# A change to a kernel

A Trainium2 kernel in raw Bass. Each change is traced through the code before it is run; then its result is given, and at the end why.

## The inputs

From the reference program:

~~~python
D_MODEL = 1024
BATCH = 1
SEQ = 512
DEPTH = 1
MEM_LEN = 256
RET_HEADS = 4
RET_HEAD_DIM = 128
RET_WIDTH = RET_HEADS * RET_HEAD_DIM
DIFF_HEADS = 4
DIFF_HALF_DIM = 64
DIFF_V_DIM = 2 * DIFF_HALF_DIM
DIFF_WIDTH = DIFF_HEADS * DIFF_V_DIM
MIX_WIDTH = RET_WIDTH + DIFF_WIDTH
IN_COLS = 4 * RET_WIDTH + 3 * DIFF_WIDTH
MEM_HEADS = 4
MEM_HEAD_DIM = D_MODEL // MEM_HEADS
D_FF = 2816
CHUNK = 128
Q_BLOCK = 128
EPS = 1e-6
NEG_BIG = -1e30
NEG_INF = -1e30
BIG = 1e30
NSA_HEADS = 16
NSA_GROUPS = 4
NSA_HPG = NSA_HEADS // NSA_GROUPS
NSA_DH = 64
NSA_SCALE = NSA_DH ** -0.5
CMP_BLOCK = 32
CMP_STRIDE = 16
CMP_HIDDEN = 128
SEL_BLOCK = 64
SEL_TOPK = 16
N_LOCAL_FORCED = 2
WINDOW = 512
SEL_QBLOCK = 32
WIN_QBLOCK = 128
ML_HEADS = 4
ML_DH = 128
ML_CHUNK = 64
CONV_WIDTH = 4
MEM_DH = 128
MEM_SCALE = MEM_DH ** -0.5
D_FF_2 = -(-8 * D_MODEL // (3 * 256)) * 256
N_BRANCH = 3
NSA_Q = NSA_HEADS * NSA_DH
NSA_KV = NSA_GROUPS * NSA_DH
ML_W = ML_HEADS * ML_DH
def setup_inputs(seed=0):
    out = dict(first_inputs(seed))
    for name, value in second_inputs(seed + 1).items():
        if name != "x":
            out[name + "_2"] = value
    return out
def setup_inputs(seed=0):
    import zlib
    import numpy as np
    out = dict(_drawn_inputs(seed))
    spreads = {}
    factors = {'norm_ffn1': 3.304,
     'ret_norm': 5.545,
     'diff_q_norm': 4.184,
     'diff_k_norm': 4.155,
     'diff_norm': 3.497,
     'norm_mem_q': 8.0,
     'norm_mem_kv': 8.0,
     'mem_q_norm': 8.0,
     'mem_k_norm': 8.0,
     'norm_ffn2': 6.054,
     'cmp_pe_k_2': 64.0,
     'ml_conv_b_2': 28.545,
     'g_mem_2': 5.377,
     'cmp_w1_k_2': 5.018,
     'cmp_w2_k_2': 5.064,
     'cmp_pe_v_2': 8.0,
     'ml_head_g_2': 8.0}
    for name, (base, spread) in spreads.items():
        noise = np.random.default_rng([zlib.crc32(name.encode()), seed]).standard_normal(out[name].shape)
        drawn = base * np.exp(spread * noise) if base else spread * noise
        out[name] = __import__('jax').numpy.asarray(drawn.astype(out[name].dtype))
    for name, factor in factors.items():
        out[name] = (out[name] * factor).astype(out[name].dtype)
    return out
~~~

## The kernel

This version passes the check below. Parts that the changes do not touch are left out, as marked.

~~~python
from contextlib import ExitStack, contextmanager
import numpy as np
import concourse.bass as bass
from concourse import mybir
F32 = mybir.dt.float32
F32R = mybir.dt.float32r
ACT = mybir.ActivationFunctionType
ALU = mybir.AluOpType
AX = mybir.AxisListType
P = 128
D = 1024
T = 512
M = 256
KD = D // P
TT = T // P
# ... lines 16 to 21 left out
CMP_L, CMP_S, CMP_N = 32, 16, 31
# ... lines 23 to 37 left out
NPAR = C_PE + CMP_L
K_ID, K_ONE, K_BLK = 0, 128, 256
# ... lines 40 to 46 left out
NORM = dict(stats=1, free3=1, rcp=1, roots=1, spreads=1, h32s=KD, hhis=KD, hlos=KD)
# ... lines 48 to 50 left out
RESCALE = dict(stats=1, free3=1, rcp=1, roots=1, spreads=1, xs=KD, squares=KD, taken=KD - 1)
# ... lines 52 to 57 left out
ADD_Z = dict(stats=1, free3=1, rcp=1, roots=1, spreads=1, dve=KD, xs=KD, squares=KD, taken=KD - 1)
ADD_Z_LAST = dict(stats=1, free3=1, rcp=1, roots=1, spreads=1, dve=KD, xs=KD)
MEM_NORM = dict(stats=1, free3=1, rcp=1, rinv=1, mems=1)
MIX = dict(products=36, splits=36, highs=36, free0=8, free1=8, free2=7, free3=2, free4=25, free5=25, free6=17, free7=9,
           strips=4, decays=4, scores=48, stats=17, spreads=16, sqs=16, rcp=16, rinv=16, normed=16, negmax=16, exps=32,
           dve=71, probs=16, turned=16, outs=8, gated=3, cats=4, hhis=KD, hlos=KD, plows=3, xs=8, squares=KD, sums=KD - 1,
# ... lines 64 to 66 left out
KV1 = dict(products=16, pieces=2, free0=2, free1=2, free2=2, free3=2, free4=1, free5=1, free6=1, free7=1, sqs=1, rcp=1, rinv=1,
           turned=1, dve=2)
MEMA = dict(products=16, splits=16, highs=16, free0=4, free1=4, free2=4, free4=4, free5=4, free6=8, free7=4, stats=4,
            spreads=4, sqs=4, rcp=4, rinv=4, normed=4, scores=8, negmax=8, dve=20, probs=8, turned=8, outs=8, hhis=KD,
            hlos=KD, plows=3, xs=8, squares=KD, sums=KD - 1, cleared=1)
CMP = dict(products=4, splits=4, highs=4, free0=2, free1=2, dve=2, acts=2, stats=2, free3=2, turned=2, free6=2)
STEPS = 16 * GROUPS
QUARTERS = STEPS // 4
NSA = dict(products=16, splits=16, highs=16, free0=7, free1=7, free2=9, free3=STEPS, free4=STEPS + GROUPS,
           free5=STEPS + GROUPS, free6=STEPS, free7=5, twins=GROUPS, cscores=2 * GROUPS, cmps=GROUPS, cexps=GROUPS,
           cprobs=GROUPS, cturned=GROUPS, scores=2 * STEPS, exps=2 * STEPS, probs=2 * STEPS, turned=2 * STEPS, outs=8,
# ... lines 78 to 82 left out
GATES = dict(outs=1, free7=1, gates=1, acts=5, free2=1, dve=4, stats=2, free3=2, turned=1, free6=1)
SPREAD = dict(scores=8, free4=4, free5=4)
ML = dict(products=4, splits=4, highs=4, free0=2, free1=1, free2=1, heads=1, dve=15, convs=2, exps=4, scores=4, free4=2,
          free5=2, outs=1, turned=1, free6=1, free7=1, sqs=1, stats=1, free3=1, rcp=1, rinv=1, cats=1)
KV2 = dict(products=8, free0=1, free1=1, free4=1, free5=1)
MEM2 = dict(products=4, splits=4, highs=4, free0=2, free1=2, scores=8, free4=4, free5=4, negmax=8, dve=16, probs=8,
            turned=8, free6=8, outs=4, free7=4)
# ... lines 90 to 108 left out
    def at(self, name, more=0):
        value = self.base.get(name, 0) + more
        if self.turn is not None and self.events.get(name, 0):
            value = self.turn * self.events[name] + value
        return value
# ... lines 114 to 126 left out
def build(nc, xT, memT, mem2T, par, con, tab, headtab, w8, w7, w4, gatew, cmpw1, cmpw2, outT):
    with ExitStack() as ctx:
# ... lines 129 to 134 left out
        bank = [ctx.enter_context(nc.psum_tensor(f"bank{b}", [P, 512], F32)) for b in range(8)]
# ... lines 136 to 169 left out
        w1c = big[:, :].rearrange("p (l h) -> p l h", l=CMP_L)
# ... lines 171 to 177 left out
        kvc = hid[:, 8:13, :]
# ... lines 179 to 185 left out
        rows = hid[:, 18:22, :]
# ... lines 187 to 199 left out
        ident, ones, blocks64 = consts[:, K_ID:K_ID + P], consts[:, K_ONE:K_ONE + P], consts[:, K_BLK:K_BLK + P]
# ... lines 201 to 228 left out
        products = sem("panel_products")
        stats = sem("sums_over_partitions")
        scores = sem("scores_made")
        turned = sem("probs_turned")
# ... lines 233 to 266 left out
        splits = sem("panels_split")
# ... lines 268 to 271 left out
        def _(sp):
# ... lines 273 to 371 left out
            done = TOTAL["xs"] - KD
            for k in range(KD):
                sp.wait_ge(xs, done + k + 1)
# ... lines 375 to 377 left out
        def _(pool):
            n = Counts()
            pool.memset(nought, 0.0)
            def clear_sum(stat):
                pool.wait_ge(stats, n.at("stats", stat))
# ... lines 383 to 402 left out
            def split_turns(turns, events, panels, last=None, between=None):
                with n.turns(pool, turns, events) as i:
                    for nth, j in enumerate(panels):
                        split(nth, j, "act" if last is None else last[nth] if nth < 2 else panels[nth - 2] + 1)
                        if nth == 1 and between is not None:
                            between(i)
# ... lines 409 to 474 left out
            pool.wait_ge(stats, n.at("stats"))
# ... lines 476 to 495 left out
        def _(pe):
# ... lines 497 to 509 left out
            def h_panel(nth, out, stationary_tokens=False, ready=None, between=None, moving=(hhi, hlo),
                        kt=KD, start=True, stop=True):
                high, low = (parts[nth % 2][:, c, :, :] for c in range(2))
                mhi, mlo = moving
                pe.wait_ge(splits, n.at("splits", nth + 1))
                if stationary_tokens:
                    for t in range(TT):
                        tokens = slice(t * P, (t + 1) * P)
                        if t >= 1 and between is not None:
                            between(t)
                        for k in range(KD):
                            pe.matmul(out(t), mhi[:, k, tokens], high[:, k, :], start=(k == 0), stop=False)
                            pe.matmul(out(t), mhi[:, k, tokens], low[:, k, :], start=False, stop=False)
                            mm = pe.matmul(out(t), mlo[:, k, tokens], high[:, k, :], start=False, stop=(k == KD - 1))
                else:
                    for k in range(kt):
                        if ready is not None:
                            pe.wait_ge(hhis, ready - kt + k + 1)
                        pe.matmul(out, high[:, k, :], mhi[:, k, :], start=(start and k == 0), stop=False)
                        pe.matmul(out, low[:, k, :], mhi[:, k, :], start=False, stop=False)
                    if between is not None:
                        between()
                    for k in range(kt):
                        if ready is not None:
                            pe.wait_ge(hlos, ready - kt + k + 1)
                        mm = pe.matmul(out, high[:, k, :], mlo[:, k, :], start=False, stop=(stop and k == kt - 1))
                mm.then_inc(products, 1)
            def emptied(b, more=0):
                pe.wait_ge(free[b], n.at(f"free{b}", more))
            def stat(k, matrix, *sources):
# ... lines 540 to 544 left out
                mm.then_inc(stats, 1)
# ... lines 546 to 548 left out
            def norm_columns():
# ... lines 550 to 558 left out
                mm.then_inc(stats, 1)
            def tile_columns(k, freed=0):
# ... lines 561 to 566 left out
                mm.then_inc(taken if k < KD - 1 else stats, 1)
# ... lines 568 to 572 left out
            def norm_spread():
                pe.wait_ge(roots, n.at("roots", 1))
                for t in range(TT):
                    mm = pe.transpose(bank[3][:, t * P:(t + 1) * P], root_ms[:, t:t + 1].to_broadcast([P, P]), ident)
# ... lines 577 to 580 left out
            def ffn(memory=False):
# ... lines 582 to 584 left out
                with n.turns(pe, KF // 2, FFN_UP):
                    for u in range(2):
                        emptied(0, u)
                        h_panel(2 * u, bank[0][:, :], ready=h_done if u == 0 else None)
                        emptied(1, u)
                        h_panel(2 * u + 1, bank[1][:, :])
# ... lines 591 to 593 left out
                for c, k in enumerate(CHUNKS):
                    for m in range(KD):
                        if c == 0:
                            emptied(m)
                        h_panel(c * KD + m, bank[m][:, :], ready=None if m else n.at("hlos", sum(CHUNKS[:c + 1])),
                                moving=stores[c % 2], kt=k, start=(c == 0), stop=(c == len(CHUNKS) - 1))
                n.past(FFN_DOWN)
            def out_product(events):
                for m in range(KD):
# ... lines 603 to 608 left out
                    h_panel(m, bank[m % 2][:, :], ready=None if m else n.at("hlos", KD))
# ... lines 610 to 616 left out
            def turn_probs(k, tile, source, p):
                pe.wait_ge(probs, n.at("probs", p))
                emptied(6, k)
                for b in range(tile):
                    mm = pe.transpose(bank[6][:, b * P:(b + 1) * P], source[:, b * P:(b + 1) * P], ident)
                mm.then_inc(turned, 1)
# ... lines 623 to 661 left out
            for h in range(HEADS):
                for c in range(2):
                    for t in range(MT):
                        mm = pe.transpose(bank[h][:, c * M + t * P:c * M + (t + 1) * P],
                                          km[:, 2 * (h // 2) + t, (2 * (h % 2) + c) * P:(2 * (h % 2) + c + 1) * P], ident)
            mm.then_inc(turned, 1)
# ... lines 668 to 671 left out
            def values(p, banks, ready=None):
                q, (high, low) = p % 4, (parts[p % 2][:, c, :, :] for c in range(2))
                pe.wait_ge(splits, n.at("splits", p + 1))
                for t in range(TT):
                    tokens = slice(t * P, (t + 1) * P)
# ... lines 677 to 685 left out
                for t in range(TT):
                    tokens = slice(t * P, (t + 1) * P)
# ... lines 688 to 708 left out
            def column_sums(v, matrix=ones[:, 0:1]):
# ... lines 710 to 716 left out
                mm.then_inc(stats, 1)
            def spread(v, w=1):
                pe.wait_ge(rinvs, n.at("rinv", v + 1))
                for t in range(TT):
                    r = rinv[:, t * P:(t + 1) * P] if w == 2 else root_ms[:, t:t + 1].to_broadcast([P, P])
                    mm = pe.transpose(bank[3][:, t * P:(t + 1) * P], r, ident)
# ... lines 723 to 739 left out
            def paired_scores(i, row):
                if row == 0:
                    pe.wait_ge(normed, n.at("normed", NORM_K[i] + 1))
                for m in range(2):
                    half = slice(64 * m, 64 * m + 64)
                    emptied(4 + m, 1 + 6 * i + row)
                    pe.matmul(bank[4 + m][:, 0:(row + 1) * P], qs[half, 0, row * P:(row + 1) * P],
                              ks[half, 0, 0:(row + 1) * P], start=True, stop=True).then_inc(scores, 1)
            def turn_row(i, row):
                pe.wait_ge(probs, n.at("probs", 4 * i + row + 1))
                emptied(6, 1 + 4 * i + row)
                for b in range(row + 1):
                    mm = pe.transpose(bank[6][:, b * P:(b + 1) * P], o_sb[:, row % 2, b * P:(b + 1) * P], ident)
                mm.then_inc(turned, 1)
# ... lines 754 to 766 left out
            pe.matmul(bank[3][:, 0:2], ones[0:64, :], lprod[0:64, :], start=True, stop=True).then_inc(stats, 1)
# ... lines 768 to 904 left out
            def query_sums(h):
# ... lines 906 to 911 left out
                mm.then_inc(stats, 1)
# ... lines 913 to 921 left out
            def turn_pair(h, pair):
                pe.wait_ge(probs, n.at("probs", 2 * h + pair + 1))
                emptied(6, 2 * h + pair)
                for j in range(MT):
                    for s in range(2):
                        mm = pe.transpose(bank[6][:, j * M + s * P:j * M + (s + 1) * P],
                                          exm[2 * pair + s][:, j * P:(j + 1) * P], ident)
                mm.then_inc(turned, 1)
# ... lines 930 to 966 left out
            query(1, 0, 24)
            for h in range(HEADS - 1):
                a, b = 2 * h + 2, 2 * h + 3
                query(a, 0, 3)
                query_sums(h)
                query(a, 3, 9)
                spread(h)
                query(a, 9, 15)
                memory_scores(h, 0)
                query(a, 15, 19)
                memory_scores(h, 1)
                query(a, 19, 24)
                query(b, 0, 6)
                turn_pair(h, 0)
                query(b, 6, 14)
                turn_pair(h, 1)
                query(b, 14, 20)
                memory_out(h, 0)
                memory_out(h, 1)
                query(b, 20, 24)
            h = HEADS - 1
            query_sums(h)
            finished(8, 0, 3)
            spread(h)
            finished(8, 3, 6)
            memory_scores(h, 0)
            finished(9, 0, 2)
            memory_scores(h, 1)
            finished(9, 2, 5)
            turn_pair(h, 0)
            finished(9, 5, 6)
            finished(8, 0, 6, True)
            turn_pair(h, 1)
            finished(9, 0, 6, True)
            memory_out(h, 0)
            memory_out(h, 1)
            last_pair(8)
            last_pair(9)
            for p in range(10, 16):
                query(p, 0, 24)
            n.past(MEMA)
            norm()
            n.past(NORM)
            ffn(True)
            def second_keys(h, a=0, b=KD):
                if a == 0:
                    pe.wait_ge(loaded[h], 16 * n.at(f"loads{h}", 1))
                    if h == 0:
                        pe.wait_ge(mems, n.at("mems"))
                    if h % 2 == 0:
                        emptied(h // 2)
                for k in range(a, b):
                    mm = pe.matmul(bank[h // 2][:, h % 2 * M:(h % 2 + 1) * M], slot[h][:, k, :], memh[:, k, :],
                                   start=(k == 0), stop=(k == KD - 1))
                if b == KD:
                    mm.then_inc(products, 1)
            def second_values(q):
                pe.wait_ge(loaded[q], 16 * n.at(f"loads{q}", 2))
                for t in range(MT):
                    if q == 0:
                        emptied(4 + t)
                    out = bank[4 + t][:, :].rearrange("p (h c) -> p h c", h=HEADS)
                    for j in range(2):
                        mm = pe.matmul(out, memh[:, 2 * q + j, t * P:(t + 1) * P], slot[q][:, j::2, :],
                                       start=(q == 0 and j == 0), stop=(q == 3 and j == 1))
                mm.then_inc(products, 1)
            second_keys(0)
            norm_columns()
            second_keys(1)
            norm_spread()
            for k in range(KD):
                second_keys(2 + k // 4, 2 * (k % 4), 2 * (k % 4) + 2)
                tile_columns(k, RESCALE["free3"])
            second_values(0)
            n.past(RESCALE)
            norm_spread()
            n.past(NORM)
            for q in range(1, 4):
                second_values(q)
            n.past(KV2)
# ... lines 1047 to 1068 stand in the diff
                mm = pe.matmul(bank[3][0:4, t * P:T], lf[:, 1, t, :], tables[:, K_CUM:K_CUM + T - t * P],
                               start=(t == 0), stop=(t == TT - 1))
            mm.then_inc(stats, 1)
            emptied(6)
            for t in range(TT):
                pe.matmul(bank[6][0:4, t * P:T], lf[:, 2, t, :], tables[:, K_CUM:K_CUM + T - t * P],
                          start=(t == 0), stop=False)
            for t in range(TT):
# ... lines 1077 to 1102 stand in the diff
            for g in range(GROUPS):
                mm = pe.matmul(bank[6][:, 64 * g:64 * (g + 1)], hidv[:, g, :, :].rearrange("p a b -> p (a b)"),
                               w2[:, P:P + 64], start=True, stop=True)
            mm.then_inc(turned, 1)
            n.past(CMP)
            def sparse_panel(c, a, b):
                p, out = c if c < 3 else c + 4, bank[c % 2][:, :]
                high, low = (parts[p % 2][:, part, :, :] for part in range(2))
                if a == 0:
                    pe.wait_ge(splits, n.at("splits", p + 1))
                    emptied(c % 2, earlier(c))
                for m in range(a, b):
                    k = m // 2 if m < 16 else m - 16
                    mm = pe.matmul(out, (low if m < 16 and m % 2 else high)[:, k, :], (hhi if m < 16 else hlo)[:, k, :],
                                   start=(m == 0), stop=(m == 23))
                if b == 24:
                    mm.then_inc(products, 1)
            def sparse_values(q, a, b):
                high, low = (parts[(3 + q) % 2][:, part, :, :] for part in range(2))
                if a == 0:
                    pe.wait_ge(splits, n.at("splits", 3 + q + 1))
                for m in range(a, b):
                    t, j = (m // 4, m // 2 % 2) if m < 16 else ((m - 16) // 2, m % 2)
                    at = (0, 1, 2, 7)[t]
                    if q == 0 and m < 16 and m % 4 == 0:
                        emptied(at, (2, 1, 0, 0)[t])
                    out = bank[at][:, :].rearrange("p (h c) -> p h c", h=GROUPS)
                    mm = pe.matmul(out, (hhi if m < 16 else hlo)[:, 2 * q + j, t * P:(t + 1) * P],
                                   (low if m < 16 and m % 2 else high)[:, j::2, :],
                                   start=(q == 0 and m < 16 and m % 4 == 0), stop=(q == 3 and m >= 16 and j == 1))
                if b == 24:
                    mm.then_inc(products, 1)
            def woven(first, count, piece):
                while count:
                    p, a = divmod(first, 24)
                    b = min(24, a + count)
                    piece(p, a, b)
                    first, count = first + b - a, count - (b - a)
            def compressed_scores(g):
                for odd in range(2):
                    emptied((3 * g + odd) % 2, earlier(3 * g + odd) + 1)
                    emptied(4 + odd, 17 * g)
                if g == 0:
                    emptied(3)
                for t in range(TT):
                    for pair in range(2):
                        for odd in range(2):
                            half, at = slice(64 * odd, 64 * odd + 64), (2 * t + pair) * 32
                            mm = pe.matmul(bank[4 + odd][:, at:at + CMP_N], q_of[g][half, pair, t * P:(t + 1) * P],
                                           kc_of[half, g, :], start=True, stop=True)
                            if t == TT - 1 and pair == 1:
                                mm.then_inc(cscores, 1)
            def turn_compressed(g):
                pe.wait_ge(cprobs, n.at("cprobs", g + 1))
                emptied(2, 1 + 2 * g)
                for t in range(TT):
                    mm = pe.transpose(bank[2][:, t * P:(t + 1) * P], ssum[:, t * P:(t + 1) * P], ident)
                mm.then_inc(cturned, 1)
            def sparse_scores(s):
                g, pair, br, row = s // 16, s // 8 % 2, s // 4 % 2, s % 4
                if s % 16 == 0:
                    pe.wait_ge(twins, 32 * n.at("twins", g + 1))
                for odd in range(2):
                    half = slice(64 * odd, 64 * odd + 64)
                    emptied(4 + odd, 17 * g + 1 + s % 16)
                    pe.matmul(bank[4 + odd][:, 0:(row + 1) * P], q_of[g][half, pair, row * P:(row + 1) * P],
                              k_of[g][half, br, 0:(row + 1) * P], start=True, stop=True).then_inc(scores, 1)
            def turn_sparse(s):
                pe.wait_ge(probs, n.at("probs", 2 * s + 2))
                for odd in range(2):
                    emptied((6, 3)[odd], s)
                    for b in range(s % 4 + 1):
                        mm = pe.transpose(bank[(6, 3)[odd]][:, b * P:(b + 1) * P],
                                          exs[(2 * s + odd) % 4][:, b * P:(b + 1) * P], ident)
                    mm.then_inc(turned, 1)
            def sparse_out(c):
                g, pair, br = c // 4, c // 2 % 2, c % 2
                out = bank[(7, 2)[pair]]
                emptied(6, 4 * c + 4)
                emptied(3, 4 * c + 4)
# ... lines 1183 to 1224 left out
            for s in range(8):
                scores_of(s, [ident[0:4, s % 4:s % 4 + 1].to_broadcast([4, P])],
                          [rows[0:4, 1 if s < 4 else 3, :]], T)
# ... lines 1228 to 1231 left out
            def mlstm_turn(tails):
                emptied(0)
                h_panel(0, bank[0][:, :])
                emptied(1)
                h_panel(1, bank[1][:, :], between=tails[0])
                emptied(2)
                h_panel(2, lambda t: bank[2][:, t * P:(t + 1) * P], True)
                emptied(0, 1)
                h_panel(3, bank[0][:, :])
# ... lines 1241 to 1256 left out
                mm.then_inc(turned, 1)
# ... lines 1258 to 1313 left out
            with n.turns(pe, KD, MERGE):
                for j, (k0, kt) in enumerate(((0, 8), (8, 4), (12, 4))):
                    emptied(0, j)
                    h_panel(j, bank[0][:, :])
# ... lines 1318 to 1329 left out
        def _(act):
# ... lines 1331 to 1349 left out
            def column_root():
# ... lines 1351 to 1353 left out
                copy(rinv[:, :], bank[3][:, :], 3)
            def head_square(k, half, source, read):
                act.wait_ge(stats, n.at("stats", read))
                act.activation(sqh[:, half, 0:source.shape[1]], source, ACT.Square).then_inc(sqs, 1)
            def copy(out, source, b, scale=1.0):
                act.activation(out, source, ACT.Copy, scale=scale).then_inc(free[b], 1)
# ... lines 1360 to 1379 left out
            def z_square(k):
                act.wait_ge(products, n.at("products", k + 1))
                square(k, k % 2, bank[k % 2][:, :])
                copy(hid[:, k, :], bank[k % 2][:, :], k % 2)
# ... lines 1384 to 1414 left out
            def z_square_down(m):
                act.wait_ge(products, n.at("products", DOWN - KD + m + 1))
                square(m, m % 2, bank[m][:, :])
                copy(big8[:, m, :], bank[m][:, :], m)
# ... lines 1419 to 1456 left out
            def place_turned(k, i, blocks):
                act.wait_ge(turned, n.at("turned", k + 1))
                copy(PT[:, 0:blocks, i * P:(i + 1) * P],
# ... lines 1460 to 1478 left out
            for f in range(2):
                for t in range(MT):
                    b, at = 2 * f + t, 4 * f + 2 * t
                    act.activation(km[:, b, 0:M], bank[b][:, 0:M], ACT.Copy, scale=root_ms[:, at:at + 1])
                    copy(km[:, b, M:2 * M], bank[b][:, M:2 * M], b, root_ms[:, at + 1:at + 2])
            act.wait_ge(turned, n.at("turned", 1))
            for h in range(HEADS):
                copy(km[:, h, :], bank[h][:, :], h)
            act.wait_ge(products, n.at("products", 16))
            for f in range(2):
                for t in range(MT):
                    copy(vm[:, t, f * 512:(f + 1) * 512], bank[4 + 2 * f + t][:, :], 4 + 2 * f + t)
            n.past(KV1)
            def head_squares(v, b, out, gain):
                if v >= 2:
                    act.wait_ge(stats, n.at("stats", v))
                act.activation(sqh[:, v % 2, :], bank[b][:, :], ACT.Square).then_inc(sqs, 1)
                copy(out, bank[b][:, :], b, gain)
# ... lines 1497 to 1503 left out
            def row_exponentials(i, row):
                act.wait_ge(negmaxs, n.at("negmax", 4 * i + row + 1))
                for m in range(2):
                    a, width = 2 * (row % 2) + m, (row + 1) * P
# ... lines 1508 to 1523 left out
            act.wait_ge(stats, n.at("stats", 1))
            act.activation(le, bank[3][:, 0:2], ACT.Exp).then_inc(free[3], 1)
            act.wait_ge(products, n.at("products", 8))
            for t in range(TT):
                copy(vd[:, t, :], bank[4 + t][:, :], 4 + t)
            for i in range(HEADS):
                q, k, rq, rk, rg = range(8 + 5 * i, 13 + 5 * i)
                if i >= 1:
                    act.wait_ge(products, n.at("products", rg - 5 + 1))
                    act.wait_ge(cats, n.at("cats", i - 1))
                    copy(silu[:, 0, :], bank[(rg - 5 - 8) % 3][:, :], (rg - 5 - 8) % 3)
# ... lines 1535 to 1555 left out
                copy(qs[:, 1, :], bank[(rq - 8) % 3][:, :], (rq - 8) % 3)
# ... lines 1557 to 1563 left out
                copy(ks[:, 1, :], bank[(rk - 8) % 3][:, :], (rk - 8) % 3)
# ... lines 1565 to 1582 left out
            act.wait_ge(outs, n.at("outs", 2 * i + 2))
            head_squares(NORM_R[i], 7, hid[:, i, :], params[:, C_RET:C_RET + 1])
            head_root(NORM_R[i])
            act.wait_ge(normed, n.at("normed", NORM_D[i] + 1))
            high_tile(7)
            act.wait_ge(cats, n.at("cats", HEADS))
            high_tile(3)
            for p in range(30, 36):
                high_part(p, p % RING, p - 1, load=1 + p // RING)
                x_square(p - 30)
            for k in range(KD - 2, KD):
                x_square(k)
            n.past(MIX)
            norm()
            def query_tiles(h):
                for c in range(2):
                    p = 2 * h + c
                    act.wait_ge(products, n.at("products", p + 1))
                    if c == 0 and h >= 1:
                        act.wait_ge(stats, n.at("stats", h))
                    made = act.activation(sqh[:, c, :], bank[c][:, :], ACT.Square)
                    if c == 1:
                        made.then_inc(sqs, 1)
                    copy((qs, ks)[h % 2][:, c, :], bank[c][:, :], c, gqk[:, c:c + 1])
                    dense_high(p + 2, 2)
                head_root(h)
            def memory_exponentials(h, pair):
                act.wait_ge(negmaxs, n.at("negmax", 2 * h + pair + 1))
                for s in range(2):
                    a = 2 * pair + s
                    made = act.activation(exm[a][:, 0:M], bank[4 + pair][:, s * M:(s + 1) * M], ACT.Exp,
                                          bias=negmax4[:, a:a + 1], accum_out=esum[:, a:a + 1])
                made.then_inc(free[4 + pair], 1)
            def place_pair(h, pair):
                act.wait_ge(turned, n.at("turned", 2 * h + pair + 1))
                copy(PT[:, 2 * (h % 2):2 * (h % 2) + 2, pair * M:(pair + 1) * M],
                     bank[6][:, :].rearrange("p (j n) -> p j n", j=MT), 6)
            for h in range(HEADS):
                query_tiles(h)
                if h == HEADS - 1:
                    for k in range(3):
                        high_tile(k)
                if h >= 1:
                    for c in range(2):
                        act.wait_ge(outs, n.at("outs", 2 * h - 1 + c))
                        copy(hid[:, 2 * h - 2 + c, :], bank[(7, 2)[c]][:, :], (7, 2)[c])
                if h == HEADS - 1:
                    for k in range(3, 6):
                        b = (7, 2)[k % 2]
                        act.wait_ge(free[b], n.at(f"free{b}", k // 2 + 1))
                        high_tile(k)
                memory_exponentials(h, 0)
                memory_exponentials(h, 1)
                place_pair(h, 0)
                place_pair(h, 1)
            for c in range(2):
                act.wait_ge(outs, n.at("outs", 7 + c))
                act.activation(hhi[:, 6 + c, :], bank[(7, 2)[c]][:, :], ACT.Copy).then_inc(hhis, 1)
            act.dma_start(memh[:, :, :], mem2T).then_inc(mem_loaded, 16)
            for p in range(10, 16):
                high_part(p, p % RING, p - 1, load=1 + p // RING)
                x_square(p - 10)
            for k in range(KD - 2, KD):
                x_square(k)
            n.past(MEMA)
            norm(ffn=True)
            ffn_of_memory(2)
            act.wait_ge(products, n.at("products"))
            act.dma_start(w1c[:, :, :], cmpw1).then_inc(cmp_loaded, 16)
            column_root()
            for k in range(KD):
                act.wait_ge(xs, n.at("xs", k + 1))
                tile_square(k, x[:, k, :])
            n.past(RESCALE)
            norm()
            act.wait_ge(products, n.at("products", 8))
            for b in range(2):
                copy(k2[:, 2 * b:2 * b + 2, :], bank[b][:, :].rearrange("p (h m) -> p h m", h=2), b)
            for t in range(MT):
                copy(v2[:, t, :], bank[4 + t][:, :], 4 + t)
# ... lines 1663 to 1668 stand in the diff
            act.wait_ge(free[2], n.at("free2", 1))
            act.activation(lf[:, 3, :, :], ifp[:, :, 4:8], ACT.Abs).then_inc(acts, 1)
            act.wait_ge(acts, 2)
# ... lines 1672 to 1682 stand in the diff
            for g in (2, 3):
                place_group(g)
            all_n, bias_at = GROUPS * CMP_N, GROUPS * CMP_N
            act.wait_ge(stats, n.at("stats", 1))
            act.activation(pebias[:, 0:1], bank[3][:, bias_at:bias_at + 1], ACT.Copy).then_inc(acts, 1)
            act.wait_ge(acts, n.at("acts", 1))
            act.activation(hidk, bank[3][:, 0:all_n], ACT.Silu, bias=pebias[:, 0:1]).then_inc(free[3], 1)
            act.wait_ge(turned, n.at("turned", 1))
            act.activation(pebias[:, 1:2], bank[6][:, bias_at:bias_at + 1], ACT.Copy).then_inc(acts, 1)
            act.wait_ge(acts, n.at("acts", 2))
            act.wait_ge(dves, n.at("dve", 2))
            for a in range(4):
                mm = act.activation(hidv[:, :, a, 0:CMP_N], bank[6][:, 0:all_n].rearrange("p (g b) -> p g b", g=GROUPS),
                                    ACT.Silu, bias=pebias[:, 1:2])
            mm.then_inc(free[6], 1)
            act.wait_ge(stats, n.at("stats", 2))
            copy(kc_all, bank[3][:, 0:all_n], 3)
            n.past(CMP)
            def query_or_key(c):
                g, p = c // 3, c if c < 3 else c + 4
                act.wait_ge(products, n.at("products", p + 1))
                if c % 3 < 2:
                    copy(q_of[g][:, c % 3, :], bank[c % 2][:, :], c % 2, 64 ** -0.5)
                    return
                k, b = k_of[g], c % 2
                act.activation(k[0:64, 0, :], bank[b][0:64, :], ACT.Copy, scale=-1.0)
                copy(k[64:P, 1, :], bank[b][64:P, :], b, -1.0)
                act.wait_ge(free[b], n.at(f"free{b}", earlier(c) + 1))
                act.dma_start(k[64:P, 0, :], k[0:64, 0, :]).then_inc(twins, 16)
                act.dma_start(k[0:64, 1, :], k[64:P, 1, :]).then_inc(twins, 16)
            def place_sparse(s):
                row = s % 4
                for odd in range(2):
                    act.wait_ge(turned, n.at("turned", 2 * s + odd + 1))
                    b = (6, 3)[odd]
                    copy(PTs[odd][:, 0:row + 1, row * P:(row + 1) * P],
                         bank[b][:, 0:(row + 1) * P].rearrange("p (a b) -> p a b", a=row + 1), b)
            def sparse_exponentials(s):
                for odd in range(2):
                    b, k, width = 4 + odd, (2 * s + odd) % 4, (s % 4 + 1) * P
                    act.wait_ge(free[b], n.at(f"free{b}", s // 16 * 17 + 1 + s % 16 + 1))
                    act.activation(exs[k][:, 0:width], scs[k][:, 0:width], ACT.Exp, bias=least[:, k:k + 1], scale=-1.0,
                                   accum_out=esum[:, k:k + 1]).then_inc(exps, 1)
            for c in range(3):
                query_or_key(c)
            panels_made = 3 * 24
            for s in range(STEPS + 3):
                g, p = s // 16, s % 16
                if s == 5:
                    act.wait_ge(products, n.at("products", 7))
                    for t, b in enumerate((0, 1, 2, 7)):
                        copy(v_sparse[:, t, :], bank[b][:, :], b)
                if p == 5 and s < STEPS:
                    act.wait_ge(cturned, n.at("cturned", g + 1))
                    copy(PTc, bank[2][:, :], 2)
                if 2 <= s < STEPS + 2:
                    place_sparse(s - 2)
                if s < STEPS:
                    sparse_exponentials(s)
                if s < STEPS and p == 0:
                    act.wait_ge(cmps, n.at("cmps", g + 1))
                    act.activation(e16, c16, ACT.Exp).then_inc(cexps, 1)
                if s >= 10 and s % 8 == 3 or s == STEPS + 2:
                    c = (s - 8) // 8
                    act.wait_ge(outs, n.at("outs", c + 1))
                    copy(hid[:, c, :], bank[(7, 2)[c % 2]][:, :], (7, 2)[c % 2])
                fill = V_FILL[p] if g == 0 and p < len(V_FILL) else FILL[p] if 0 < g < GROUPS - 1 and p < len(FILL) else (0, 0)
                if s >= 5:
                    for c in range(panels_made // 24, (panels_made + sum(fill)) // 24):
                        query_or_key(c)
                    panels_made += sum(fill)
            n.past(NSA)
            for s in range(8):
                act.wait_ge(scores, n.at("scores", s + 1))
                copy((negM if s < 4 else emb)[:, s % 4, :], bank[4 + s % 2][:, :], 4 + s % 2,
                     -1.0 if s < 4 else 1.0)
            n.past(SPREAD)
            act.wait_ge(pads, 1)
            with n.turns(act, HEADS, ML):
                for c in range(2):
                    act.wait_ge(products, n.at("products", c + 1))
                    copy(xp[:, c, 3:T + 3], bank[c][:, :], c)
# ... lines 1765 to 1768 left out
                copy(vs[:, :], bank[2][:, :], 2)
# ... lines 1770 to 1775 left out
                act.wait_ge(turned, n.at("turned", 1))
# ... lines 1777 to 1780 left out
            def second_query_tile(p):
                act.wait_ge(products, n.at("products", p + 1))
                copy(qs[:, p % 2, :], bank[p % 2][:, :], p % 2, P ** -0.5)
            second_query_tile(0)
            def second_out(h):
                act.wait_ge(outs, n.at("outs", h + 1))
                copy(hid[:, 12 + h, :], bank[7][:, :], 7)
# ... lines 1788 to 1823 left out
        def _(dve):
            n = Counts()
            means = [0]
            def reciprocal_mean(k, r, scale, eps, width=T):
                dve.wait_ge(stats, n.at("stats", k + 1))
# ... lines 1829 to 1843 left out
            def column_mean():
                dve.wait_ge(stats, n.at("stats", 1))
# ... lines 1846 to 1861 left out
            def ffn_up():
                done = 0
                for turns, early in EARLY:
                    with n.turns(dve, turns, FFN_UP) as i:
                        for u in range(2):
                            dve.wait_ge(free[0], n.at("free0", u + 1))
                            dve.wait_ge(products, n.at("products", 2 * u + 2))
                            dve.tensor_tensor(tile(hid, i * 2 + (2 * done + u)), silu[:, u, :], bank[1][:, :],
                                              ALU.mult).then_inc(free[1], 1)
                    done += turns
# ... lines 1872 to 1942 left out
            done = [0]
            def step(instruction):
                instruction.then_inc(dves, 1)
                done[0] += 1
                return done[0]
            def inverse_mean(v, scale, eps, w=1):
                dve.wait_ge(stats, n.at("stats", 1 + v + 1))
# ... lines 1950 to 1960 left out
            def row_scores(i, row):
                width = (row + 1) * P
                for m in range(2):
                    a = 2 * (row % 2) + m
                    dve.wait_ge(scores, n.at("scores", 12 * i + 2 * row + m + 1))
                    dve.tensor_tensor_reduce(scm[a][:, 0:width], bank[4 + m][:, 0:width], strip[:, T - width:T], 1.0, -3e38,
                                             ALU.add, ALU.max, maxs4[:, a:a + 1]).then_inc(free[4 + m], 1)
                for m in range(2):
                    dve.wait_ge(free[4 + m], n.at(f"free{4 + m}", 1 + 6 * i + row + 1))
                at = slice(2 * (row % 2), 2 * (row % 2) + 2)
                dve.tensor_scalar(negmax4[:, at], maxs4[:, at], -1.0, None, ALU.mult).then_inc(negmaxs, 1)
            def row_difference(i, row):
                width, a = (row + 1) * P, 2 * (row % 2)
                r0, r1 = rsm[:, a:a + 1], rsm[:, a + 1:a + 2]
                e0, e1 = exm[a][:, 0:width], exm[a + 1][:, 0:width]
                dve.wait_ge(exps, n.at("exps", 8 * i + 2 * row + 2))
# ... lines 1977 to 1981 left out
                if 4 * i + row >= 2:
                    dve.wait_ge(turned, n.at("turned", 4 * i + row - 1))
                dve.scalar_tensor_tensor(o_sb[:, row % 2, 0:width], e1, r1, e0, ALU.mult, ALU.add).then_inc(probs, 1)
# ... lines 1985 to 2060 left out
            assert done[0] == MIX["dve"], done
            n.past(MIX)
            norm(G_MEMQ)
            done[0] = 0
            def memory_maxima(h, pair):
                at = slice(2 * pair, 2 * pair + 2)
# ... lines 2067 to 2071 left out
            def memory_probs(h, pair):
                at = slice(2 * pair, 2 * pair + 2)
# ... lines 2074 to 2079 left out
            for h in range(HEADS):
                dve.wait_ge(stats, n.at("stats", h + 1))
# ... lines 2082 to 2105 left out
            assert done[0] == MEMA["dve"], done
# ... lines 2107 to 2128 left out
            dve.wait_ge(turned, n.at("turned", 1))
            dve.tensor_copy(rows[0:4, 0, :], bank[6][0:4, :]).then_inc(free[6], 1)
            dve.wait_ge(free[6], n.at("free6", 1))
            dve.tensor_tensor_scan(rows[0:4, 1, :], rows[0:4, 0, :], rows[0:4, 0, :], 0.0, ALU.max,
                                   ALU.max).then_inc(dves, 1)
            dve.wait_ge(dves, n.at("dve", 4))
            dve.wait_ge(stats, n.at("stats", 1))
            dve.tensor_tensor(rows[0:4, 2, :], bank[3][0:4, :], rows[0:4, 1, :], ALU.add).then_inc(free[3], 1)
            dve.wait_ge(stats, n.at("stats", 2))
# ... lines 2138 to 2140 left out
            dve.tensor_copy(kvc[:, GROUPS, 0:CMP_L], params[:, C_PE:C_PE + CMP_L]).then_inc(dves, 1)
# ... lines 2142 to 2144 left out
            dve.wait_ge(turned, n.at("turned", 2))
            for a in range(4):
                rows_a, at = slice(32 * a, 32 * a + 32), a // 2 * P + 64 * (a % 2)
# ... lines 2148 to 2151 left out
            done[0] = 0
# ... lines 2153 to 2188 left out
            def sparse_probs(s):
                g, pair, br, row, a = s // 16, s // 8 % 2, s // 4 % 2, s % 4, 2 * s % 4
# ... lines 2191 to 2193 left out
                for odd in range(2):
                    e, gate = exs[a + odd][:, 0:(row + 1) * P], 12 * g + 3 * (2 * pair + odd) + 1 + br
                    dve.tensor_scalar(e, e, rsm[:, a + odd:a + odd + 1], gates[:, row, gate:gate + 1], ALU.mult,
# ... lines 2197 to 2207 left out
            assert done[0] == NSA["dve"], done
            n.past(NSA)
            n.past(SPREAD)
            dve.wait_ge(turned, n.at("turned"))
# ... lines 2212 to 2251 left out
            done[0] = 0
# ... lines 2253 to 2289 left out
TOTAL = {"xs": 1 + 2 * KD + 3 * KD}
# ... lines 2291 to 2294 left out
def _tables():
# ... lines 2296 to 2305 left out
    for t in range(TT):
        ok = (np.arange(CMP_N)[None, :] * CMP_S + CMP_L - 1) <= (t * P + r)[:, None]
# ... lines 2308 to 2318 left out
def kernel(**inputs):
# ... lines 2320 to 2323 left out
    I = {k: _np.asarray(v) for k, v in inputs.items()}
    def W(name):
        return I[name][0]
    def cols(start, width=P):
        return slice(start, start + width)
# ... lines 2329 to 2414 left out
~~~

## The check

Each version is built for the chip and then run in the instruction-level simulator with its race detector on. The run must end, and the outputs must be finite and agree with the reference within bounds. A version can fail by a data race, a semaphore race, a deadlock, NaN or inf, wrong values, a read of memory that it has not written, or a refusal by the build. The simulator fills memory that was never written with NaN and refuses most reads of bytes that still belong to an earlier tile.

## Change 1, to the kernel above

~~~diff
--- before.py
+++ after.py
@@ -1047,22 +1047,30 @@
             def group_product(g):
                 emptied(g % 2, g // 2)
                 h_panel(g, bank[g % 2][:, :], ready=None if g else n.at("hlos"))
+            def gate_columns():
+                emptied(6, 1)
+                emptied(3, 1)
+                for t in range(TT):
+                    mm = pe.matmul(bank[3][:, 4 * t:4 * t + 4], rows[0:4, 0, t * P:(t + 1) * P], ident[0:4, 0:4],
+                                   start=True, stop=True)
+                mm.then_inc(stats, 1)
             pe.wait_ge(tables_loaded, 16)
             pe.wait_ge(params_loaded, 16)
             pe.wait_ge(cmp_loaded, 48)
+            group_product(0)
             pe.wait_ge(h32s, n.at("h32s"))
             emptied(7)
             for k in range(KD):
                 mm = pe.matmul(bank[7][0:GATE_COLS, :], gate_w[:, k, :], h32[:, k, :], start=(k == 0), stop=(k == KD - 1))
             mm.then_inc(outs, 1)
-            group_product(0)
+            group_product(1)
             emptied(7, 1)
             emptied(2)
             for t in range(TT):
                 mm = pe.matmul(bank[2][:, t * GATE_COLS:(t + 1) * GATE_COLS], gate_rows[:, t * P:(t + 1) * P],
                                ident[0:GATE_COLS, 0:GATE_COLS], start=True, stop=True)
             mm.then_inc(gates_made, 1)
-            group_product(1)
+            group_product(2)
             pe.wait_ge(dves, n.at("dve", 3))
             emptied(3)
             for t in range(TT):
@@ -1077,26 +1085,21 @@
                 mm = pe.matmul(bank[6][0:4, t * P:(t + 1) * P], ifp[:, t, 0:4], ident, start=False,
                                stop=(t == TT - 1))
             mm.then_inc(turned, 1)
-            group_product(2)
-            emptied(6, 1)
-            emptied(3, 1)
-            for t in range(TT):
-                mm = pe.matmul(bank[3][:, 4 * t:4 * t + 4], rows[0:4, 0, t * P:(t + 1) * P], ident[0:4, 0:4],
-                               start=True, stop=True)
-            mm.then_inc(stats, 1)
+            h_panel(3, bank[1][:, :], between=gate_columns)
             n.past(GATES)
-            group_product(3)
             emptied(0, 2)
             emptied(1, 2)
             pe.wait_ge(dves, n.at("dve", 1))
             width = (GROUPS + 1) * CMP_N
-            for row, b, done in ((slice(0, 64), 3, stats), (slice(64, P), 6, turned)):
-                emptied(b)
-                for l in range(CMP_L):
+            emptied(3)
+            emptied(6)
+            for l in range(CMP_L):
+                for row, b, done in ((slice(0, 64), 3, stats), (slice(64, P), 6, turned)):
                     mm = pe.matmul(bank[b][:, 0:width].rearrange("p (g b) -> p g b", b=CMP_N), w1c[row, l, :],
                                    kvc[row, :, l:l + CMP_S * (CMP_N - 1) + 1:CMP_S],
                                    start=(l == 0), stop=(l == CMP_L - 1))
-                mm.then_inc(done, 1)
+                    if l == CMP_L - 1:
+                        mm.then_inc(done, 1)
             emptied(3, 1)
             pe.matmul(bank[3][:, 0:GROUPS * CMP_N], w2[:, 0:P], hidk, start=True, stop=True).then_inc(stats, 1)
             emptied(6, 1)
@@ -1663,6 +1666,10 @@
             n.past(KV2)
             act.wait_ge(outs, n.at("outs", 1))
             copy(gate_rows, bank[7][0:GATE_COLS, :], 7)
+            def place_group(g):
+                act.wait_ge(products, n.at("products", g + 1))
+                copy(kvc[:, g, :], bank[g % 2][:, :], g % 2)
+            place_group(0)
             act.wait_ge(gates_made, 1)
             g4 = bank[2][:, 0:TT * GATE_COLS].rearrange("p (t c) -> p t c", t=TT)
             act.activation(gates[:, :, :], g4[:, :, 0:48], ACT.Sigmoid).then_inc(acts, 1)
@@ -1672,11 +1679,7 @@
             act.activation(lf[:, 3, :, :], lf[:, 3, :, :], ACT.Exp, scale=-1.0).then_inc(acts, 1)
             act.wait_ge(acts, 3)
             act.activation(lf[:, 3, :, :], lf[:, 3, :, :], ACT.Ln, bias=1.0).then_inc(acts, 1)
-            def place_group(g):
-                act.wait_ge(products, n.at("products", g + 1))
-                copy(kvc[:, g, :], bank[g % 2][:, :], g % 2)
-            for g in (0, 1):
-                place_group(g)
+            place_group(1)
             act.wait_ge(free[3], n.at("free3", 1))
             act.activation(rows[0:4, 3, :], rows[0:4, 2, :], ACT.Exp, scale=-1.0).then_inc(acts, 1)
             n.past(GATES)
~~~

### Trace

1. The hunks, in order.
- PE: `gate_columns()` is defined. It waits free[6] and free[3], writes bank[3] columns 0 to 15 from `rows[0:4, 0, ...]`, and increments `stats`.
- PE: `group_product(0)` moves ahead of the gate matmul (bank[7], `outs`). `group_product(1)` moves ahead of the bank[2] transposition, and `group_product(2)` ahead of the `dves` 3 wait.
- PE: `group_product(3)` and the inline column block are removed. `h_panel(3, bank[1][:, :], between=gate_columns)` takes their place, before `n.past(GATES)`.
- PE: the compression product now alternates bank[3] (rows 0 to 63) and bank[6] (rows 64 to 127) for each `l`. Both `emptied` waits stand in front, and the increments come at the last `l`.
- ACT: `place_group(0)` moves to just after the `gate_rows` copy. `place_group(1)` stays alone after the Ln.

2. Does moving `group_product` across `n.past(GATES)` shift any count? GATES lists outs, free7, gates, acts, free2, dve, stats, free3, turned and free6. It has no products, splits, free0, free1 or hlos. So `n.at("splits", 4)` and `n.at("free1", 1)` mean the same on both sides of the call. `gate_columns` runs inside `h_panel(3)`, before `n.past(GATES)`, so its `emptied(6, 1)` and `emptied(3, 1)` keep their old targets. The counts hold.

3. Can the new start deadlock? PE makes group 0 in bank[0] (`emptied(0, 0)`), increments products to base+1, then makes the gates and increments `outs`. ACT waits `outs` 1, copies `gate_rows`, waits products base+1 and copies bank[0], raising free0 to base+1. PE makes group 1 in bank[1] after `emptied(1, 0)`, waits free7 base+1 (the `gate_rows` copy), fills bank[2] and increments `gates_made`. Group 2 calls `emptied(0, 1)`. ACT supplies that from `place_group(0)`, which needs only products base+1 and `outs` 1, both already issued. There is no cycle, and bank[0] is read before group 2 overwrites it.

4. Who orders group 3 against group 1 in bank[1]? The old call was `group_product(3)`, whose first line is `emptied(g % 2, g // 2)`, that is `emptied(1, 1)`. It waits for ACT's `copy(kvc[:, g, :], bank[g % 2][:, :], g % 2)` with g = 1. The new call is `h_panel` directly. Its own opening wait is only `pe.wait_ge(splits, n.at("splits", nth + 1))`, here base+4. `ready` is None, so no hhis or hlos wait occurs either. The first matmul, k = 0 with `start=True`, overwrites bank[1].

5. Could an earlier PE wait already imply that copy? The main PE waits ahead of it are as follows.
- free0 base+1 comes from `place_group(0)`, which precedes `place_group(1)` on ACT by the Sigmoid, Abs, Exp and Ln.
- free7 base+1 and free2 are earlier still: `emptied(2)` has more = 0.
- `dves` 3, then `emptied(3)` and `emptied(6)` with more = 0. The DVE lines behind `dves` 3 are left out. The ACT work that could feed them comes through `acts`. The fourth `acts` increment is the Ln, before `place_group(1)`. The fifth is `activation(rows[0:4, 3, :], ...)`, which waits free[3] base+1. DVE raises that only after `dve.wait_ge(stats, n.at("stats", 1))`, and PE makes that `stats` increment after its `dves` 3 wait. So `dves` 3 cannot rest on the fifth.

6. Does `splits` base+4 carry the order? The split code is left out. Panel 3 reuses `parts[1]`, whose last reader is panel 1. That reader is finished when products reaches base+2, and this says nothing of ACT's later read of bank[1]. A dependence on free[1] inside the splitter is not printed. The printed guard of this bank was PE's own `emptied(1, 1)`.

7. Does `between=gate_columns` restore it? `between()` is called after the first loop: k = 0 to 7, 16 matmuls already written into bank[1]. It waits free6 base+1 and free3 base+1. Both are DVE increments: the `tensor_copy` of bank[6], and the add into `rows[0:4, 2, :]` after `dves` 4 and `stats` 1. Neither needs `place_group(1)`. The later `emptied(1, 2)` comes after the whole panel. The hazard stays open.

8. What do the two engines do at that moment? ACT finishes Ln, then waits products base+2 (long met) and reads all 512 columns of bank[1]. The Ln result feeds the gate chain, and PE then does the bank[3] and bank[6] products. On many schedules the ACT copy may finish during those, but no semaphore says so. The Trainium skill's page on PSUM states that a TensorE write and a ScalarE access in the same bank and quadrant at once raise `PSUM_COLLISION`, and that the engines are not arbitrated. PE's write and ACT's read cover the same bytes with no chain between them.

9. Does `place_group(1)` see a false count? If PE runs on, products reaches base+3 or base+4 while ACT waits for at least base+2. The wait passes on a monotone count with PE the only incrementer printed here, so this is no semaphore race of its own.

10. Is the `between` insertion sound otherwise? `gate_columns` writes bank[3] with `start=True`, while the open group lies in bank[1]. The Trainium skill's PSUM page limits the clearing of written bits to the bank that is written, so the bank[1] sum survives. `stats` rises once for it, before `h_panel(3)` raises products. DVE's second stats wait is served as before.

11. Does the alternating compression product hold? Bank[3] takes rows 0 to 63 and bank[6] takes rows 64 to 127. Each has 32 matmuls, with start at l = 0 and stop at l = 31, and two row tiles in two different banks. `emptied(3)` and `emptied(6)` at the CMP base cover free3 2 and free6 1 of GATES. DVE supplies those from `stats` 2 and `turned` 1, both already made. Width is 5 × 31 = 155 columns, within a bank. `kvc` groups are covered by `emptied(0, 2)`, `emptied(1, 2)` and the `dves` wait. This closes.

12. Is the early `kvc[:, 0, :]` write safe? It lands in hid slot 8. `rows` is hid 18 to 21. The addresses of `gate_rows`, `lf` and `ifp` are left out, so nothing more can be settled there.

13. Weighing: counts, liveness and the interleaved product close. The one fault found is the lost `emptied(1, 1)`: PE's group 3 overwrites bank[1] with nothing ordering it after ACT's `place_group(1)` read. A race detector that follows semaphore order should report it even where the timing happens to be kind. The forecast is a data race on PSUM bank 1, the remaining doubt being an order hidden in the unseen split code.

Verdict before the run: it fails with a data race (chance of passing: 7 in 100).

### Result

The version failed with a data race.

~~~text
PsumBankConflict: PSUM bank conflict (core 0): PE WRITE(bank1) and the earlier Activation READ(bank1) both use PSUM bank 1, partitions 0-31, and nothing orders them: the earlier instruction is Activation instruction #631 and engine PE is only synchronized with Activation instructions through #630.
Prior Instruction I-10450 : ACT Activation wait:S[panel_products]>=230 out=[dt.float32@hid_set+4608:[[11264, 128], [1, 512]]] in=[dt.float32@bank1_set:[[512, 128], [1, 512]], 0, 1, 0] func=ActivationFunctionType.Copy  update:S[bank1_free]++1
Current Instruction I-5708 :  PE Matmult wait:S[panels_split]>=208 out=[dt.float32@bank1_set:[[512, 128], [1, 512]]] in=[dt.float32r@hhi_set:[[4096, 128], [1, 512]], dt.float32r@parts1_set:[[2048, 128], [1, 128]]] start_tensor_calc=True stop_tensor_calc=False tile_size=(128, 128) tile_position=(0, 0) 
~~~

## Trying a fix

Steps 4 and 5 found this fault. The message's Activation #631, waiting `panel_products` 230 and raising `bank1_free`, is `place_group(1)`; the PE matmult waiting `panels_split` 208 opens `h_panel(3, ...)`, and PE is synchronized only through #630. A repair supplies `emptied(1, 1)` before that panel.

~~~diff
--- before.py
+++ after.py
@@ -1086,4 +1086,5 @@
                                stop=(t == TT - 1))
             mm.then_inc(turned, 1)
+            emptied(1, 1)
             h_panel(3, bank[1][:, :], between=gate_columns)
             n.past(GATES)
~~~

`emptied(1, 1)` before `n.past(GATES)` keeps its count, since GATES lists no free1. ACT reaches `place_group(1)` through the Ln and earlier increments, none of which needs group 3, so no cycle arises. The remaining risk is a second fault behind the first: the early `kvc[:, 0, :]` write over a left-out buffer, or the two row tiles of the alternating compression product. Chance of passing: 84 in 100.

The patched version passed the check.

The run confirms that `emptied(1, 1)` ahead of `h_panel(3, ...)` closes the race and brings no deadlock; the patched version was not run on a chip. The patch cures the fault and keeps every part of the change, giving up only the unordered start of group 3. A `between` argument on `group_product` would mend it too. That no step up to `place_group(1)` needs group 3 rests partly on left-out DVE lines.

## Why change 1 failed

The deciding rule comes from the code and the message: PE may overwrite a bank only after a wait that covers ACT's read of it. Before the change, the first line of `group_product`, `emptied(g % 2, g // 2)`, gave that wait for group 3.

The result on a chip could be wrong. The Trainium skill's PSUM page says a TensorE write meeting a ScalarE read in one bank and quadrant raises `PSUM_COLLISION` and spoils the read. Whether the timing would meet is not run.

The trace in hindsight. The forecast before the first run was right, by the true cause. Steps 4 and 5 decided it, and both hold; step 5 placed the known order at the fourth `acts` increment, the Ln, which agrees with #630. The result settles step 6's doubt: the splitter carries no order after that copy. It also settles step 5's doubt about the DVE lines left out before `dves` 3. Step 11 took the second `free3` increment of GATES from a DVE line that is not printed, and step 12 left the addresses of `gate_rows`, `lf` and `ifp` open; the patched version keeps both arrangements and passes the simulator with its race detector, and neither arrangement was run on a chip.

To carry over. When a helper call is replaced by its inner call so that a hook can be passed, list the waits the helper made and check that each bank reuse still comes after a wait that covers the last reader, by that reader's own increment or by one ordered after it; here a wait inside `between` comes after the first 16 writes.
